# A change to a kernel

A Trainium2 kernel in raw Bass. Each change is traced through the code before it is run; then its result is given, and at the end why.

## The inputs

From the reference program:

~~~python
D_MODEL = 1024
BATCH = 1
SEQ = 256
DEPTH = 2
CHUNK = 64
EPS = 1e-6
N_A = DEPTH // 2
N_B = DEPTH - N_A
A_CHUNK = 128
A_DFF = 2 * D_MODEL
A_GROUPS = 8
A_GROUP_DIM = A_DFF // A_GROUPS
B_HEADS = 16
B_HEAD_DIM = D_MODEL // B_HEADS
N_LEFT_CHUNKS = 8
BAND = (N_LEFT_CHUNKS + 1) * CHUNK
MAX_REL = 256
ATTN_SCALE = B_HEAD_DIM ** -0.5
NEG_INF = -1e30
FFN_HIDDEN = -(-8 * D_MODEL // (3 * 256)) * 256
DEPTH_2 = 1
MEM_LEN = 256
HEAD_DIM = 64
NSA_HEADS = 8
NSA_KV_HEADS = 2
NSA_GROUP = NSA_HEADS // NSA_KV_HEADS
SB_HEADS = 8
MIX_WIDTH = (NSA_HEADS + SB_HEADS) * HEAD_DIM
CMP_LEN = 32
CMP_STRIDE = 16
CMP_HIDDEN = 256
SEL_BLOCK = 64
SEL_TOPK = 16
WINDOW = 512
Q_BLOCK = 128
ROT_DIM = HEAD_DIM // 4
ROPE_THETA = 500000.0
MEM_HEADS = 4
D_FF = 2816
NORM_EPS = 1e-6
NEG = -1e30
FORCE_SCORE = 1e4
KV_W = NSA_KV_HEADS * HEAD_DIM
IN_COLS = sum(IN_SPLITS)
_drawn_inputs = setup_inputs
def setup_inputs(seed=0):
    out = dict(first_inputs(seed))
    for name, value in second_inputs(seed + 1).items():
        if name != "x":
            out[name + "_2"] = value
    return out
def setup_inputs(seed=0):
    import zlib
    import numpy as np
    out = dict(_drawn_inputs(seed))
    spreads = {}
    factors = {'a_sgu_norm': 5.47,
     'kv_norm': 8.0,
     'b_norm': 8.0,
     'b_rel_bias': 5.303,
     'ffn_norm': 2.988,
     'nsa_q_norm_2': 8.0,
     'nsa_kc_norm_2': 8.0,
     'nsa_ks_norm_2': 8.0,
     'nsa_kw_norm_2': 8.0,
     'cmp_pos_k_2': 8.0,
     'cmp_pos_v_2': 3.128,
     'mem_x_norm_2': 8.0,
     'mem_kv_norm_2': 8.0,
     'mem_q_norm_2': 8.0,
     'mem_k_norm_2': 8.0,
     'ffn2_norm_2': 3.257}
    for name, (base, spread) in spreads.items():
        noise = np.random.default_rng([zlib.crc32(name.encode()), seed]).standard_normal(out[name].shape)
        drawn = base * np.exp(spread * noise) if base else spread * noise
        out[name] = __import__('jax').numpy.asarray(drawn.astype(out[name].dtype))
    for name, factor in factors.items():
        out[name] = (out[name] * factor).astype(out[name].dtype)
    return out
~~~

## The kernel

This version passes the check below. Parts that the changes do not touch are left out, as marked.

~~~python
import itertools
from contextlib import ExitStack
import concourse.bass as bass
import numpy as np
from concourse import mybir
ACT = mybir.ActivationFunctionType
ALU = mybir.AluOpType
AX = mybir.AxisListType
F32 = mybir.dt.float32
F32R = mybir.dt.float32r
I32 = mybir.dt.int32
D = 1024
# ... lines 13 to 30 left out
    def inc(self, name, *key, by=1):
        sem = self.sem(name)
        if self.counting:
            assert self.owner.setdefault(name, self.engine) is self.engine, name
            self.count[name] = self.count.get(name, 0) + by
            assert (name, key) not in self.value, (name, key)
            self.value[name, key] = self.count[name]
        return sem, by
# ... lines 39 to 44 left out
    def at(self, name, *key):
        return self.sem(name), 0 if self.counting else self.value[name, key]
# ... lines 47 to 96 left out
def flat(a):
    return a[:, :, :].rearrange("p a b -> p (a b)")
def half_of(parts, t):
    return [a[:, :, 128 * t:128 * t + 128] for a in parts]
def block(nc, io, out):
    ctx = ExitStack()
    sig = Signals(lambda name: ctx.enter_context(nc.semaphore(name)))
    at, inc, landed, also = sig.at, sig.inc, sig.landed, sig.also
    base = 16512
    K = 1024
# ... lines 107 to 113 left out
    xT = (mem("xThi", [128, 8, 256], F32R, o + 8 * K), mem("xTlo", [128, 8, 256], F32R, o + 16 * K))
# ... lines 115 to 118 left out
    ident = mem("ident", [128, 128], F32, o)
# ... lines 120 to 125 left out
    PS = [ctx.enter_context(nc.psum_tensor(f"ps{i}", [128, 512], F32)) for i in range(8)]
    GB, XB, DB = (0, 1), (2, 3), ((4, 5), (6, 7))
# ... lines 128 to 130 left out
    def stat(*key, n=1):
        if key not in columns:
            columns[key] = widths[0]
            widths[0] += n
            assert widths[0] <= 608
        return stats[:, columns[key]:columns[key] + n]
# ... lines 137 to 209 left out
    KT = put("KT", [128, 2, 256])
    kcT = put("kcT", [128, 30])
    vcmp = put("vcmp", [30, 64])
    rb, rb8 = put("rb", [128, 256]), put("rb8", [128, 256])
    SV = [put(f"SV{t}", [128, 512]) for t in range(2)]
    pe_ = put("pe", [128, 2, 16])
    H1 = put("H1", [30, 256])
    H1T = put("H1T", [128, 2, 30])
    w2 = put("w2", [128, 2, 2, 64])
    ZM = [put(f"zm{f}", [128, 2, 384]) for f in range(2)]
# ... lines 220 to 222 left out
    kraw = put("kraw", [30, 2, 64])
# ... lines 224 to 231 left out
    L = [put(f"L{f}", [128, 2, 384]) for f in range(4)]
# ... lines 233 to 241 left out
    def tensor(e):
        nth = itertools.count()
        take = lambda: next(nth)
# ... lines 245 to 248 left out
        def turn(bank, srcs, *key):
            for i, s in enumerate(srcs):
                m = e.transpose(PS[bank][:, 128 * i:128 * i + 128], s, ident[:, :])
            m.then_inc(*inc("turned", *key))
        def turn_x(S, t, h, bank):
            turn(bank, [x[t][:, 512 * h + 128 * i:512 * h + 128 * i + 128] for i in range(4)], "x", S, t, h)
        def used(*us):
            for u in us:
                also("product", "used", u)
        def project(key, bank, parts, pair, cols=512, kts=range(8), normed=None, last=False):
            n = units[pair[0]][1] // cols
            for kt in kts:
                u = pair[kt // n]
                if kt % n == 0 or kt == kts[0]:
                    e.wait_ge(*at("wlo", u))
                if normed and (kt % 4 == 0 or kt == kts[0]):
                    e.wait_ge(*at("xlo", *normed, kt // 4))
                b = [p[:, cols * (kt % n):cols * (kt % n + 1)] for p in slots[slot_of[u]]]
                m = three(PS[bank][:, 0:cols], [a[:, kt, :] for a in parts], b, kt == 0, kt == 7)
                if kt == 7:
                    m.then_inc(*inc("product", *key))
                    if last:
                        used(u)
                elif last and kt % n == n - 1:
                    m.then_inc(*inc("product", "used", u))
        def project_T(key, bank, parts, pair, first, done=()):
# ... lines 275 to 286 left out
        def down_bank(h, bank, parts, us, kts, first, last, fresh=False):
# ... lines 288 to 294 left out
        def sums_of_x1(S, banks, parts, us, kts, first, done):
# ... lines 296 to 298 left out
            down_bank(0, banks[0], parts, us, kts[n:], False, True).then_inc(*inc("product", "sum", S, 1, 0))
            yield
            down_bank(1, banks[1], parts, us, kts, first, True).then_inc(*inc("product", "sum", S, 1, 1))
# ... lines 302 to 308 left out
        def enter(S, before, tail, first, spare=DB[0]):
# ... lines 310 to 321 left out
        def gmlp():
# ... lines 323 to 325 left out
            e.wait_ge(*at("pool", "ident"))
# ... lines 327 to 393 left out
        def ffn(k, S, before, tail, hook=None, enter=enter):
# ... lines 395 to 443 left out
        def attention(tail):
# ... lines 445 to 465 left out
            def others():
# ... lines 467 to 470 left out
                for u in range(2):
                    for g0, g1 in ((0, 2), (2, 3)):
                        while len(wo) < g1:
                            wo.append(take())
                        for h in range(2):
                            for g in range(g0, g1):
# ... lines 477 to 480 left out
                                m = down_bank(h, O_banks[u][h], half_of(a_oT, u), wo, range(2 * g, 2 * g + 2), g == 0, False, fresh=u == 0 and h == 0)
                                if u and h:
                                    m.then_inc(*inc("product", "used", wo[g]))
# ... lines 484 to 540 left out
            wo.append(take())
            e.wait_ge(*at("aolo", 3))
            for h in range(2):
                down_bank(h, O_banks[0][h], half_of(a_oT, 0), wo, range(6, 8), False, True, fresh=h == 0).then_inc(*inc("product", "sum", "a", 0, h))
            return sums_of_x1("a", O_banks[1], half_of(a_oT, 1), wo, range(6, 8), False, wo[3:])
        def mem_keys():
            banks = XB[1], GB[0]
# ... lines 548 to 553 left out
            pair = [take(), take()]
            for t in range(2):
                e.wait_ge(*at("hid", "f2", 4, t))
                project(("mkv", t), GB[t], half_of(mT, t), pair, normed=("mem", t), last=t)
# ... lines 558 to 563 left out
        def mixer(tail):
            pair = [take(), take()]
            enter("m", "f2", tail, lambda kts: project(("A", 0), GB[0], half_of(xT, 0), pair, kts=kts, normed=("m", 0)))
            project(("A", 1), GB[1], half_of(xT, 1), pair, normed=("m", 1), last=True)
            pair = [take(), take()]
            for t in range(2):
                e.wait_ge(*at("E1", t))
                project(("Q", t), GB[t], half_of(xT, t), pair, last=t)
# ... lines 572 to 574 left out
            pair = [take(), take()]
            for t in range(2):
                e.wait_ge(*at("Qe", t))
                project(("B", t), GB[t], half_of(xT, t), pair, cols=280, last=t)
            def hidden(n, bank):
                pair = [take(), take()]
# ... lines 581 to 588 left out
                used(*pair)
            def turn_h1(n):
                e.wait_ge(*at("H1", n))
                e.wait_ge(*(at("qnT", 1) if n else at("CA", 0)))
                for i in range(2):
                    m = e.transpose(PS[2][:, 30 * i:30 * i + 30], H1[:, 128 * i:128 * i + 128], ident[0:30, 0:30])
                m.then_inc(*inc("turned", "h1", n))
# ... lines 596 to 602 left out
            def stick_scores(f, banks):
                e.wait_ge(*at("sTq", f // 2))
                for j in range(2):
                    if f > 1:
                        e.wait_ge(*at("zm", f - 2, j))
# ... lines 608 to 614 left out
            def turn_qk(t):
                e.wait_ge(*at("QKr", t))
                e.wait_ge(*(at("qnT", 0) if t else at("kraw")))
                turn(2, [QK[t][:, 2 * i:2 * i + 2, :].rearrange("p h d -> p (h d)") for i in range(4)], "q", t)
                e.wait_ge(*(at("KT", 0) if t else at("CA", 1)))
                turn(3, [QK[t][:, 8 + 2 * i:10 + 2 * i, :].rearrange("p h d -> p (h d)") for i in range(2)], "k", t)
            def nsa_scores(f, j):
                if f or j:
                    e.wait_ge(*at("nttr", *((f, 0) if j else (f - 1, 1))))
# ... lines 624 to 629 stand in the diff
                    k = kcT[p, 0:30] if what == "c" else KT[p, int(what == "w"), 0:128 * tq + 128]
                    m = e.matmul(PS[4 + bk][:, cols], q, k, start=True, stop=True)
                m.then_inc(*inc("product", "ns", f, j))
            def nsa_turn(f, j):
# ... lines 634 to 638 left out
                for i in range(2):
                    e.transpose(PS[3][:, 128 * i:128 * i + 128], a[:, 512 + 128 * i:640 + 128 * i], ident[:, :])
                for i, c in enumerate((768, 800)):
                    m = e.transpose(PS[3][0:30, 256 + 128 * i:384 + 128 * i], a[:, c:c + 30], ident[:, :])
                m.then_inc(*inc("turned", "n1", f, j))
            def stick_sums(f):
                for j in range(2):
                    ps, l = PS[6 + j], L[f][:, j, :]
                    if j == 0:
                        e.wait_ge(*at("tL", f))
                    e.wait_ge(*(at("zsum", f - 1, j) if f else at("zm", 3, j)))
# ... lines 650 to 653 left out
            def nsa_mix(f):
                for j in range(2):
                    d = nPT[j]
                    vs = [E1[t][:, 384 + 64 * j:448 + 64 * j] for t in range(2)]
                    vw = [E2[t][:, 128 + 64 * j:192 + 64 * j] for t in range(2)]
                    ps = PS[0][64 * j:64 * j + 64, 0:256]
                    steps = [[(vs[0], d[:, 512:640]), (vw[0], d[:, 640:768]), (vcmp[:, :], d[0:30, 768:896])],
                             [(vs[0], d[:, 0:128]), (vs[1], d[:, 128:256]), (vw[0], d[:, 256:384]), (vw[1], d[:, 384:512]), (vcmp[:, :], d[0:30, 896:1024])]]
                    e.wait_ge(*at("npt", f, j))
                    if j == 0:
                        e.wait_ge(*(at("olo", f - 1) if f else at("SV", 0)))
                        if f == 0:
                            e.wait_ge(*at("vcmp"))
                    for t in range(2):
                        for i, (w, v) in enumerate(steps[t]):
                            m = e.matmul(ps[:, 128 * t:128 * t + 128], w, v, start=i == 0, stop=i == len(steps[t]) - 1)
                    m.then_inc(*inc("product", "nmix", f, j))
            def stick_mix(f):
                e.wait_ge(*at("A", f))
                if f == 0:
                    e.wait_ge(*at("SV", 1))
                for j in range(2):
                    v = [SV[t][:, 64 * (2 * f + j):64 * (2 * f + j) + 64] for t in range(2)]
                    ps, a = PS[0][64 * j:64 * j + 64, 256:512], L[f][:, j, :]
# ... lines 678 to 681 left out
            pair = [take(), take()]
            for i in range(2):
                e.wait_ge(*at("E2", i))
                finish(project_T(("sk", i), GB[i], xT, pair, 256 * i, pair if i else ()))
            hidden(0, 4)
            pair = [take()]
            e.wait_ge(*at("sTk", 0))
            q = project_T(("sq", 0), GB[0], xT, pair, 0)
            ahead(q, 1)
            turn_h1(0)
            pair.append(take())
# ... lines 693 to 696 left out
            q = project_T(("sq", 1), GB[1], xT, pair, 256, pair)
            ahead(q, 2)
            stick_scores(0, (4, 5))
            stick_scores(1, (6, 7))
            finish(q)
# ... lines 702 to 719 stand in the diff
                    lhs = [a[:, :, 128 * t:128 * t + 128] for a in parts]
                    m = down_bank(h, MB[t][h], lhs, [wo.get(2 * which + i) for i in range(2)], fs, first and which == 0, last and which == 1, fresh)
                    if which == 0:
                        yield
                if last:
                    m.then_inc(*inc("product", "sum", "m", t, h))
                    used(*done)
                elif done:
                    m.then_inc(*inc("product", "used", done[0]))
                    used(*done[1:])
            for f in range(4):
                if f < 3:
                    nsa_scores(f + 1, 0)
# ... lines 733 to 739 left out
                if f < 3:
                    if f == 2:
                        wo.update({i: take() for i in (0, 2)})
                        e.wait_ge(*at("olo", 1))
                        early = out_steps(0, 0, range(0, 2), True, False, True)
                        next(early)
                    nsa_scores(f + 1, 1)
                else:
                    wo.update({i: take() for i in (1, 3)})
                    e.wait_ge(*at("olo", 2))
# ... lines 750 to 755 left out
            e.wait_ge(*at("olo", 3))
# ... lines 757 to 766 left out
        def to_mem(rest):
            def queries(t):
                project(("mq", t), 0, half_of(xT, t), wq, cols=256, normed=("c", t), last=t)
# ... lines 770 to 798 left out
            wq = [take()]
# ... lines 800 to 815 left out
            wo = [take()]
# ... lines 817 to 820 left out
            for h in range(2):
                down_bank(h, XB[h], half_of(moT, 0), wo, range(2), True, True, fresh=h == 0).then_inc(*inc("product", "sum", "c", 0, h))
            def tail():
# ... lines 824 to 829 left out
                for h in range(2):
                    m = down_bank(h, DB[1][h], half_of(moT, 1), wo, range(2), True, True)
                    m.then_inc(*inc("product", "sum", "c", 1, h))
                used(*wo)
# ... lines 834 to 856 left out
    def scalar(e):
        nth = itertools.count()
        def split(n=1):
            for _ in range(n):
                i = next(nth)
                if i < 4:
                    e.wait_ge(*at(f"raw{i // 2}{'ab'[i % 2]}", i))
                else:
                    e.wait_ge(*at(f"raw{(i - 2) % 3}a", i))
                if i == 27:
                    e.wait_ge(*at("product", "mix", 3, 1))
                elif i == 76:
                    e.wait_ge(*at("product", "aq", 3))
                elif i == 163:
                    e.wait_ge(*at("product", "smix", 3))
                elif i == 168:
                    e.wait_ge(*at("product", "sum", "m", 1, 1))
                elif slot_before[i] is not None:
                    e.wait_ge(*at("product", "used", slot_before[i]))
                hi = slots[slot_of[i]][0]
                e.activation(hi[:, 0:units[i][1]], raw_cols(i), ACT.Copy).then_inc(*inc("whi", i))
        def scaled_hi(S, t, h, parts=xT):
            e.wait_ge(*at("xmul", S, t, h))
            e.activation(parts[0][:, 4 * h:4 * h + 4, 128 * t:128 * t + 128], tmp[h][:, :, :], ACT.Copy).then_inc(*inc("xhi", S, t, h))
        def square_sum(S, t, src, cols=D):
            e.activation(junk[:, 0:cols], src, ACT.Square, accum_out=stat("ss", S, t)).then_inc(*inc("ssq", S, t))
        def squares(name, key, dst, src):
            e.activation(dst, src, ACT.Square).then_inc(*inc("sq", name, *key))
        def copy(dst, src, name, *key, scale=1.0):
            e.activation(dst, src, ACT.Copy, scale=scale).then_inc(*inc(name, *key))
# ... lines 887 to 897 left out
        def gmlp():
            e.wait_ge(*at("pool", "mhalf"))
            e.activation(stat("first use"), stat("mhalf"), ACT.Gelu)
# ... lines 901 to 913 left out
            for c in range(4):
                for t in range(2):
# ... lines 916 to 920 left out
                    e.activation(ub[t][:, :], PS[GB[t]][:, :], ACT.Gelu, scale=stat("r", "g", t)).then_inc(*inc("gelu", "v", c, t))
# ... lines 922 to 924 left out
                    copy(vparts[t][0][:, 512 * c:512 * c + 512], ub[t][:, :], "vhi", c, t)
                    if c == 3 and t:
                        e.wait_ge(*at("wslo", 0))
                    e.activation(junk[:, 0:512], ub[t][:, :], ACT.Square, accum_out=stat("vss", c, t)).then_inc(*inc("vsq", c, t))
                    if c == 3:
                        e.wait_ge(*at("wsm", t))
                        copy(flat(wsp[t][0]), junk[:, :], "wshi", t)
                split((3, 2, 2, 2)[c])
            def u_gelu(c, t):
                e.wait_ge(*at("product", "u", c, t))
                e.wait_ge(*(at("turned", "uv", c - 1, t) if c else at("vlo", 3, t)))
                e.activation(ub[t][:, :], PS[GB[t]][:, :], ACT.Gelu, scale=stat("r", "g", t)).then_inc(*inc("gelu", "u", c, t))
            def hi(c, t):
                e.wait_ge(*at("turned", "uv", c, t))
# ... lines 939 to 942 left out
                copy(flat(uvT[t][0]), PS[XB[1]][:, :], "uvhi", c, t)
# ... lines 944 to 952 left out
        def ffn(S, at_chunk, second):
            def gated(c, t):
# ... lines 955 to 959 left out
                e.activation(sil[t][:, :], PS[GB[t]][:, 0:256], ACT.Silu, scale=stat("r", S, t)).then_inc(*inc("silu", S, c, t))
            def hi(c, t):
                e.wait_ge(*at("turned", "hid", S, c, t))
                if c:
                    e.wait_ge(*at("product", "down", S, c - 1, t))
                copy(flat(hT[t][0]), PS[XB[t]][:, 0:256], "hidhi", S, c, t)
# ... lines 966 to 976 left out
        def attention():
# ... lines 978 to 980 left out
            def keep_v(g, t):
# ... lines 982 to 984 left out
                copy(a_v[t][:, 512 * g:512 * g + 512], PS[GB[t]][:, :], "av", g, t, scale=stat("r", "a", t))
# ... lines 986 to 994 left out
            def exps(g):
                nm, sm = stat("anm", g, n=8), stat("asm", g, n=8)
                for i in (0, 2):
                    e.wait_ge(*at("anm", g, i))
                    for j in (i, i + 1):
                        for c, cs in enumerate((slice(0, 256), slice(256, 384))):
                            k = 2 * j + c
                            m = e.activation(a_s[j][:, cs], a_s[j][:, cs], ACT.Exp, bias=nm[:, k:k + 1], accum_out=sm[:, k:k + 1])
                    m.then_inc(*inc("aexp", g, i))
            def turned_p(g, j):
                e.wait_ge(*at("turned", "ap", g, j))
                copy(flat(a_pT[1]), PS[XB[1]][:, 0:384], "apt1", g, j)
            for g in range(4):
# ... lines 1008 to 1016 left out
                copy(a_oT[0][:, 2 * g:2 * g + 2, :].rearrange("p a b -> p (a b)"), PS[7][:, :], "aohi", g)
            split(3)
        def mem_keys():
# ... lines 1020 to 1025 left out
            for t in range(2):
                e.wait_ge(*at("product", "mkv", t))
                e.wait_ge(*at("pool", "rstd", "mem", t))
                copy(kv[t][:, :], PS[GB[t]][:, 0:256], "mke", t, scale=stat("r", "mem", t))
                copy(vm[t][:, :], PS[GB[t]][:, 256:512], "vm", t, scale=stat("r", "mem", t))
# ... lines 1031 to 1035 left out
        def mixer():
# ... lines 1037 to 1039 left out
            def keep(t, dst, cols, name):
                e.wait_ge(*at("product", name[0] if name != "E1" and name != "E2" else {"E1": "A", "E2": "B"}[name], t))
                copy(dst, PS[GB[t]][:, 0:cols], name, t, scale=stat("r", "m", t))
            for t in range(2):
                e.wait_ge(*at("pool", "rstd", "m", t))
                keep(t, E1[t][:, :], 512, "E1")
                e.wait_ge(*at("E1", t))
# ... lines 1047 to 1054 stand in the diff
                    p = slice(64 * par, 64 * par + 64)
                    m = e.activation(CA[p, :, 64 * t:64 * t + 64], v[p, :, :, par], ACT.Copy)
                m.then_inc(*inc("CA", t))
                e.wait_ge(*at("product", "Q", t))
                copy(QK[t][:, 0:8, :].rearrange("p (f k) d -> p k f d", k=2), PS[GB[t]][:, :].rearrange("p (k f d) -> p k f d", k=2, f=4), "Qe", t, scale=stat("r", "m", t))
                e.activation(QK[t][:, 8:10, :].rearrange("p h d -> p (h d)"), E1[t][:, 256:384], ACT.Copy)
            def blocks(n):
                e.wait_ge(*at("Ff", n))
                copy(F[n][0][:, :, :], junk[:, 0:480].rearrange("p (j c) -> p j c", j=16), "Fhi", n)
            def hidden(n, bank):
                e.wait_ge(*at("product", "h1", n))
                if n:
                    e.wait_ge(*at("turned", "h1", 0))
                e.activation(H1[:, :], PS[bank][0:30, 0:256], ACT.Gelu_apprx_tanh).then_inc(*inc("H1", n))
            def turned_qk(t):
                cs = slice(128 * t, 128 * t + 128)
                e.wait_ge(*at("turned", "q", t))
# ... lines 1072 to 1082 stand in the diff
                keep(t, E2[t][:, :], 280, "E2")
                if not t:
                    split()
                e.wait_ge(*at("E2", t))
                copy(QK[t][:, 10:12, :].rearrange("p h d -> p (h d)"), E2[t][:, 0:128], "QKw", t)
# ... lines 1088 to 1093 left out
            split()
            hidden(0, 4)
            split()
            e.wait_ge(*at("kraw"))
# ... lines 1098 to 1116 stand in the diff
            def exps(f, j):
                nm, sm = stat("nnm", f, j, n=6), stat("nsm", f, j, n=6)
                e.wait_ge(*at("nnm", f, j))
                for n, (cs, *_) in enumerate(pieces):
                    m = e.activation(nsb[j][:, cs], nsb[j][:, cs], ACT.Exp, bias=nm[:, n:n + 1], accum_out=sm[:, n:n + 1])
                m.then_inc(*inc("nexp", f, j))
            def turned_p(f, j):
                d = nPT[j]
                e.wait_ge(*at("turned", "n0", f, j))
                e.activation(d[:, 0:512], PS[2][:, :], ACT.Copy)
                e.wait_ge(*at("turned", "n1", f, j))
                e.activation(d[:, 512:768], PS[3][:, 0:256], ACT.Copy)
                copy(d[0:30, 768:1024], PS[3][0:30, 256:512], "npt", f, j)
            for t in range(2):
                exps(0, t)
                e.wait_ge(*at("product", "sv", t))
                copy(SV[t][:, :], PS[GB[t]][:, :], "SV", t, scale=stat("r", "m", t))
            for f in range(4):
                if f:
                    e.wait_ge(*at("product", "nmix", f - 1, 0))
                turned_p(f, 0)
                if f < 3:
                    exps(f + 1, 0)
                e.wait_ge(*at("zsum", f, 1))
                e.activation(flat(L[f]), flat(ZM[f]), ACT.Exp).then_inc(*inc("A", f))
# ... lines 1142 to 1152 left out
        def to_mem():
            def queries(t):
                e.wait_ge(*at("product", "mq", t))
                e.wait_ge(*at("pool", "rstd", "c", t))
                copy(mq[t][:, :, :].rearrange("p h d -> p (h d)"), PS[0][:, 0:256], "mqe", t, scale=stat("r", "c", t))
                e.wait_ge(*at("mqe", t))
                squares("mq", (t,), junk[:, 0:256].rearrange("p (h d) -> p h d", h=4), mq[t][:, :, :])
            def turned_q(t):
                e.wait_ge(*at("turned", "mq", t))
                copy(mqT[:, :, 128 * t:128 * t + 128], PS[1][:, 0:256].rearrange("p (a b) -> p a b", a=2), "mqT", t, scale=0.125)
            def exps(t, banks):
                nm, sm, r = stat("mnm", t, n=4), stat("msm", t, n=4), stat("r", "mq", t, n=4)
                e.wait_ge(*at("mnm", t))
                for j in range(4):
                    m = e.activation(msb[t][:, j, :], PS[banks[j % 2]][:, 256 * (j // 2):256 * (j // 2) + 256], ACT.Exp,
                                     bias=nm[:, j:j + 1], scale=r[:, j:j + 1], accum_out=sm[:, j:j + 1])
                m.then_inc(*inc("mexp", t))
            def turned_p(t, banks):
                for f in range(2):
                    e.wait_ge(*at("turned", "mp", t, f))
                    if t:
                        e.wait_ge(*at("product", "mmix", 0, f))
                    copy(flat(mPT[f]), PS[banks[f]][:, :], "mpt", t, f)
            def hi(t, bank):
                e.wait_ge(*at("product", "mmix", t, 1))
                copy(half_of(moT, t)[0], PS[bank][:, 0:256].rearrange("p (a b) -> p a b", a=2), "mohi", t)
# ... lines 1179 to 1250 left out
    def vector(e):
        nth = itertools.count()
        def split(n=1):
            for _ in range(n):
                i = next(nth)
                hi, lo = slots[slot_of[i]]
                cols = units[i][1]
                e.wait_ge(*at("whi", i))
                e.tensor_tensor(lo[:, 0:cols], raw_cols(i), hi[:, 0:cols].bitcast(F32), ALU.subtract).then_inc(*inc("wlo", i))
        def scale(S, t, h, bank, g):
            if S == "aq":
                e.wait_ge(*(at("xlo", "aq", 0, h) if t else at("xlo", "a", 1, h)))
            else:
                e.wait_ge(*at("turned", "x", S, t, h))
            e.tensor_tensor(tmp[h][:, :, :], PS[bank][:, :].rearrange("p (k n) -> p k n", k=4),
                            g[:, 4 * h:4 * h + 4].unsqueeze(2).to_broadcast([128, 4, 128]), ALU.mult).then_inc(*inc("xmul", S, t, h))
# ... lines 1267 to 1270 left out
        def scaled(S, t, banks, g, parts=xT):
            for h in range(2):
                scale(S, t, h, banks[h], g)
            for h in range(2):
                scaled_lo(S, t, h, parts)
        def residual(S, t, h, bank, factor=1.0):
# ... lines 1277 to 1280 left out
            else:
                m = e.scalar_tensor_tensor(out=xs, in0=PS[bank][:, :], scalar=factor, in1=xs, op0=ALU.mult, op1=ALU.add)
            m.then_inc(*inc("res", S, t, h))
        def enter(S, before, banks, g, factor=1.0, spare=DB[0], late=None, whiten=None):
            for h in range(2):
                residual(before, 0, h, banks[0][h], factor)
            for h in range(2):
                scale(S, 0, h, XB[h], g)
                scaled_lo(S, 0, h, xT)
# ... lines 1290 to 1299 left out
        def gmlp():
# ... lines 1301 to 1309 left out
            for c in range(4):
                for t in range(2):
# ... lines 1312 to 1314 left out
                    if c == 3:
                        e.wait_ge(*at("pool", "vrstd", t))
                        e.wait_ge(*at("vsq", 3, t))
                        e.tensor_scalar(junk[:, :], flat(ws), stat("vr", t), None, op0=ALU.mult).then_inc(*inc("wsm", t))
# ... lines 1319 to 1322 left out
            def gate(c, t):
# ... lines 1324 to 1327 left out
                e.tensor_tensor(m, PS[XB[0]][:, :], gs[c % 2][:, :], ALU.mult).then_inc(*inc("spm", c, t))
# ... lines 1329 to 1349 left out
        def ffn(S, at_chunk):
            def gated(c, t):
                e.wait_ge(*at("silu", S, c, t))
                e.scalar_tensor_tensor(out=hid[t][:, :], in0=PS[GB[t]][:, 256:512], scalar=stat("r", S, t), in1=sil[t][:, :], op0=ALU.mult, op1=ALU.mult).then_inc(*inc("hid", S, c, t))
# ... lines 1354 to 1365 left out
        def rms_rows(S):
            for t in range(2):
# ... lines 1368 to 1370 left out
                e.tensor_copy(junk[:, 128 * t:128 * t + 128], stat("r", S, t).to_broadcast([128, 128])).then_inc(*inc("rrow", S, t))
        def rms_out(S, rb, rb8):
            for t in range(2):
                cs = slice(128 * t, 128 * t + 128)
                e.wait_ge(*at("turned", "rms", S, t))
                e.tensor_copy(rb[:, cs], PS[6 + t][:, 0:128]).then_inc(*inc("rb", S, t))
                e.wait_ge(*at("rb", S, t))
                e.tensor_scalar(rb8[:, cs], rb[:, cs], 0.125, None, op0=ALU.mult).then_inc(*inc("rb8", S, t))
        def attention():
# ... lines 1380 to 1387 left out
            def keys(g, what):
                dst, scale = (a_kT, a_rb) if what == "k" else (a_qT, a_rb8)
# ... lines 1390 to 1392 left out
                e.tensor_tensor(dst[g % 2][:, :, :], PS[GB[what == "q"]][:, :].rearrange("p (a b) -> p a b", a=2),
                                scale[:, :].unsqueeze(1).to_broadcast([128, 2, 256]), ALU.mult).then_inc(*inc(f"a{what}T", g))
            cols = ((slice(0, 256), slice(0, 256)), (slice(256, 384), slice(0, 128)))
            def scores(g):
                nm = stat("anm", g, n=8)
                for i in (0, 2):
                    mx = stat("amx", g, i, n=4)
# ... lines 1400 to 1408 left out
                    e.tensor_scalar(nm[:, 2 * i:2 * i + 4], mx, -1.0, None, op0=ALU.mult).then_inc(*inc("anm", g, i))
                    if g == 1 and i == 0:
                        split()
            def weights(g):
                sm, rc = stat("asm", g, n=8), stat("arc", g, n=8)
                for i in (0, 2):
# ... lines 1415 to 1417 left out
                    for j in (i, i + 1):
                        for c, (cs, _) in enumerate(cols):
                            m = e.tensor_scalar(a_s[j][:, cs], a_s[j][:, cs], rc[:, 2 * j + c:2 * j + c + 1], None, op0=ALU.mult)
                        m.then_inc(*inc("apn", g, j))
            def turned_p(g, j):
                e.wait_ge(*at("turned", "ap", g, j))
                e.tensor_copy(flat(a_pT[0]), PS[XB[0]][:, 0:384]).then_inc(*inc("apt0", g, j))
# ... lines 1425 to 1440 left out
        def mixer_angles():
# ... lines 1442 to 1451 left out
            done(e.tensor_tensor(ang[:, :, :, :], posf[:, :].unsqueeze(2).unsqueeze(3).to_broadcast(sh), freq[:, :].unsqueeze(1).unsqueeze(1).to_broadcast(sh), ALU.mult))
            for i in range(2):
                m = e.tensor_scalar(cyc[:, :, i, :], ang[:, :, i, :], 1.0 / (2 * np.pi), 0.25 * i, op0=ALU.mult, op1=ALU.add)
# ... lines 1455 to 1458 left out
            for c in TWO_PI:
                done(e.scalar_tensor_tensor(out=a, in0=w, scalar=-c, in1=a, op0=ALU.mult, op1=ALU.add))
# ... lines 1461 to 1464 left out
            e.tensor_scalar(cs_[:, :, 16:24], ang[:, :, 0, :], -1.0, None, op0=ALU.mult)
            e.tensor_copy(cs_[:, :, 24:32], ang[:, :, 0, :]).then_inc(*inc("cs"))
        def square_sums(name, key, n, rows=128, scratch=None):
            e.wait_ge(*at("sq", name, *key))
            e.tensor_reduce(stat("ss", name, *key, n=n)[0:rows], scratch, AX.X, ALU.add).then_inc(*inc("ss", name, *key))
        def head_norm(name, key, a, n, g, rows=128):
            r = stat("r", name, *key, n=n)[0:rows]
            e.wait_ge(*at("pool", "rstd", name, *key))
            e.tensor_tensor(a, a, r.unsqueeze(2).to_broadcast([rows, n, 64]), ALU.mult).then_inc(*inc("normed", name, *key))
            e.wait_ge(*at("normed", name, *key))
            return e.tensor_tensor(a, a, g, ALU.mult)
        def rope(name, key, a, n, cs, w, rows=128):
            sh = [rows, n, 8]
            e.wait_ge(*at("gained", name, *key))
            e.tensor_tensor(w[:, :, 0:8], a[:, :, 8:16], cs[:, 16:24].unsqueeze(1).to_broadcast(sh), ALU.mult)
            e.tensor_tensor(w[:, :, 8:16], a[:, :, 0:8], cs[:, 24:32].unsqueeze(1).to_broadcast(sh), ALU.mult).then_inc(*inc("crossed", name, *key))
            e.wait_ge(*at("crossed", name, *key))
            e.tensor_tensor(a[:, :, 0:16], a[:, :, 0:16], cs[:, 0:16].unsqueeze(1).to_broadcast([rows, n, 16]), ALU.mult).then_inc(*inc("turnd", name, *key))
            e.wait_ge(*at("turnd", name, *key))
            return e.tensor_tensor(a[:, :, 0:16], a[:, :, 0:16], w, ALU.add)
        def mem_keys():
            banks = XB[1], GB[0]
# ... lines 1487 to 1496 left out
            for t in range(2):
                e.wait_ge(*at("turned", "km", t))
                e.tensor_copy(kmT[:, :, 128 * t:128 * t + 128], PS[banks[t]][:, 0:256].rearrange("p (a b) -> p a b", a=2)).then_inc(*inc("kmT", t))
            yield
        def whiten(t):
            if t == 0:
                e.wait_ge(*at("gfin"))
            e.wait_ge(*at("turned", "x", "f2", t, 1))
            e.wait_ge(*at("pool", "rstd", "fin", t))
            e.scalar_tensor_tensor(out=x[t][:, :], in0=x[t][:, :], scalar=stat("r", "fin", t), in1=gfin[:, :], op0=ALU.mult, op1=ALU.mult).then_inc(*inc("white", t))
        def mixer():
# ... lines 1508 to 1529 left out
            def norm_qk(t):
# ... lines 1531 to 1536 left out
                e.wait_ge(*at("turned", "c", t))
                w = tmp[t][:, 0:2, :].rearrange("p a b -> p (a b)")[:, 0:192].rearrange("p (h d) -> p h d", h=12)
                rope("qk", (t,), a, 12, cs_[:, t, :], w).then_inc(*inc("QKr", t))
            def stick_T(what, i):
                dst, scale = (sT[0], rb8) if what == "q" else (sT[1], rb)
# ... lines 1542 to 1544 left out
                e.tensor_tensor(dst[:, 2 * i:2 * i + 2, :], PS[GB[i]][:, :].rearrange("p (a b) -> p a b", a=2),
                                scale[:, :].unsqueeze(1).to_broadcast([128, 2, 256]), ALU.mult).then_inc(*inc("sT" + what, i))
            def h1_T(n):
                e.wait_ge(*at("turned", "h1", n))
                e.tensor_copy(flat(H1T), PS[2][:, 0:60]).then_inc(*inc("H1T", n))
            def stick_z(f, banks):
                for j in range(2):
                    e.wait_ge(*at("product", "st", f, j))
# ... lines 1553 to 1558 stand in the diff
            flat_blocks(1)
            split(2)
            square_sums("qk", (0,), 12, scratch=qk_squares)
            stick_T("k", 0)
            square_sums("qk", (1,), 12, scratch=qk_squares)
            stick_T("k", 1)
            split()
            h1_T(0)
# ... lines 1567 to 1570 left out
            e.tensor_copy(kraw[:, 0, :], PS[2][0:30, 256:320]).then_inc(*inc("kraw"))
# ... lines 1572 to 1575 left out
            a = kraw[:, 0:1, :]
            e.wait_ge(*at("gkc"))
            head_norm("kc", (), a, 1, gkc[:, :].unsqueeze(1), 30).then_inc(*inc("gained", "kc"))
            rope("kc", (), a, 1, cs_[0:30, 2, :], kw_[:, :, :], 30).then_inc(*inc("kcr"))
            e.wait_ge(*at("kcr"))
            e.tensor_copy(kraw[:, 1, :], kraw[:, 0, :]).then_inc(*inc("key"))
            e.wait_ge(*at("pool", "masks"))
# ... lines 1583 to 1596 stand in the diff
                e.tensor_scalar(g, g, 1e38, 1.0, op0=ALU.min, op1=ALU.add).then_inc(*inc("gden", t))
                e.wait_ge(*at("gden", t))
                e.reciprocal(g, g).then_inc(*inc("gate", t))
            def nsa_max(f, j):
                mx, nm = stat("nmx", f, j, n=6), stat("nnm", f, j, n=6)
                e.wait_ge(*at("product", "ns", f, j))
                if f:
                    e.wait_ge(*at("turned", "n1", f - 1, j))
# ... lines 1605 to 1609 left out
                e.tensor_scalar(nm, mx, -1.0, 1e29, op0=ALU.mult, op1=ALU.min).then_inc(*inc("nnm", f, j))
            def nsa_weights(f, j):
                sm, rc = stat("nsm", f, j, n=6), stat("nrc", f, j, n=6)
# ... lines 1613 to 1620 left out
                e.tensor_tensor(rv, rv, G[:, :, 12 * j + 3 * f:12 * j + 3 * f + 3], ALU.mult).then_inc(*inc("nw3", f, j))
                e.wait_ge(*at("nw3", f, j))
                for n, (cs, *_) in enumerate(pieces):
                    m = e.tensor_scalar(nsb[j][:, cs], nsb[j][:, cs], rc[:, n:n + 1], None, op0=ALU.mult)
                m.then_inc(*inc("nw", f, j))
            def outs(f):
# ... lines 1627 to 1629 left out
                m.then_inc(*inc("olo", f))
            def sums(f):
                for j in range(2):
                    e.wait_ge(*at("product", "ss", f, j))
                    e.tensor_tensor(ZM[f][:, j, :], ZM[f][:, j, :], PS[6 + j][:, 0:384], ALU.subtract).then_inc(*inc("zsum", f, j))
            nsa_max(0, 0)
            nsa_max(0, 1)
            for f in range(4):
                e.wait_ge(*at("softplus", f))
                e.scalar_tensor_tensor(out=flat(L[f]), in0=flat(ZM[f]), scalar=0.0, in1=flat(L[f]), op0=ALU.max, op1=ALU.add).then_inc(*inc("tL", f))
# ... lines 1640 to 1656 left out
        def to_mem():
            def scores_max(t, banks):
                mx, nm = stat("mmx", t, n=4), stat("mnm", t, n=4)
# ... lines 1660 to 1665 left out
                e.tensor_tensor(nm, mx, stat("r", "mq", t, n=4), ALU.mult).then_inc(*inc("mnm", t))
            def weights(t):
                sm, rc = stat("msm", t, n=4), stat("mrc", t, n=4)
# ... lines 1669 to 1671 left out
                for f in range(2):
                    e.tensor_tensor(msb[t][:, 2 * f:2 * f + 2, :], msb[t][:, 2 * f:2 * f + 2, :], rc[:, 2 * f:2 * f + 2].unsqueeze(2).to_broadcast([128, 2, 256]), ALU.mult).then_inc(*inc("mw", t, f))
            def lo(t, bank):
                evac_lo(half_of(moT, t), PS[bank][:, 0:256].rearrange("p (a b) -> p a b", a=2), "mohi", "molo", t)
# ... lines 1676 to 1683 left out
            scale("c", 1, 0, DB[0][0], gain(7))
            residual("m", 1, 1, MB[1][1])
            scaled_lo("c", 1, 0, xT)
            scale("c", 1, 1, DB[0][1], gain(7))
            scaled_lo("c", 1, 1, xT)
# ... lines 1689 to 1717 left out
        gg = stat("gg", n=8)
        e.tensor_tensor(gg, gain(10), gain(5), ALU.mult).then_inc(*inc("gg"))
# ... lines 1720 to 1742 left out
    def gpsimd(e):
# ... lines 1744 to 1746 left out
        def rstd(S, *key, n=1, rows=128, width=1024, of="ssq", r="r"):
            ss, m, to = (stat(k, S, *key, n=n)[0:rows] for k in ("ss", "mean", r))
            h = stat("mhalf")[0:rows]
            e.wait_ge(*at(of, S, *key))
            done(e.tensor_scalar(m, ss, 1.0 / width, EPS, op0=ALU.mult, op1=ALU.add), "mean", S, *key)
# ... lines 1752 to 1755 left out
        def heads(name, key, n, rows=128):
            rstd(name, *key, n=n, rows=rows, width=64, of="ss")
        done(e.iota(iota_t[:, :], [[1, 128]], base=0, channel_multiplier=-1), "iota")
        done(e.tensor_scalar(ident[:, :], iota_t[:, :], 0.0, None, op0=ALU.is_equal), "ident")
# ... lines 1760 to 1772 left out
        def bias(g):
            e.wait_ge(*at(f"bias{g % 2}", g))
# ... lines 1775 to 1815 left out
    def sync(e):
# ... lines 1817 to 1832 left out
        def load_bias(g):
            e.wait_ge(*(at("attr", g - 2, 3) if g > 1 else at("res", "g", 1, 1)))
            src = bass.AP(tensor=io["rel"].tensor, offset=513 * 4 * g + 129, ap=[[1, 128], [513, 4], [1, 256]])
            e.dma_start(a_b[g % 2][:, :, :], src).then_inc(*landed(f"bias{g % 2}", g))
# ... lines 1837 to 1896 left out
        sig.engine = program
# ... lines 1898 to 1969 left out
~~~

## The check

Each version is built for the chip and then run in the instruction-level simulator with its race detector on. The run must end, and the outputs must be finite and agree with the reference within bounds. A version can fail by a data race, a semaphore race, a deadlock, NaN or inf, wrong values, a read of memory that it has not written, or a refusal by the build. The simulator fills memory that was never written with NaN and refuses most reads of bytes that still belong to an earlier tile.

## Change 1, to the kernel above

~~~diff
--- before.py
+++ after.py
@@ -624,6 +624,7 @@
                 else:
                     e.wait_ge(*at("zm", 2, 1))
                     e.wait_ge(*at("kcT"))
+                    e.wait_ge(*at("KT", 1))
                 p = slice(64 * j, 64 * j + 64)
                 for n, (_, bk, cols, tq, what) in enumerate(pieces):
                     q = qnT[p, f, 128 * tq:128 * tq + 128]
@@ -702,18 +703,22 @@
             turn_qk(0)
             hidden(1, GB[0])
             turn_qk(1)
+            e.wait_ge(*at("key"))
+            e.transpose(PS[1][:, 0:30], kraw[:, :, :].rearrange("p a b -> p (a b)"), ident[0:30, 0:30]).then_inc(*inc("turned", "key"))
             stick_scores(2, (4, 5))
             stick_scores(3, (6, 7))
+            pair = [take(), take()]
+            e.wait_ge(*at("H1", 1))
+            project(("sv", 0), GB[0], half_of(xT, 0), pair, kts=range(4))
             turn_h1(1)
-            e.wait_ge(*at("key"))
-            e.wait_ge(*at("KT", 1))
-            e.transpose(PS[3][:, 0:30], kraw[:, :, :].rearrange("p a b -> p (a b)"), ident[0:30, 0:30]).then_inc(*inc("turned", "key"))
+            e.wait_ge(*at("kcT"))
+            project(("sv", 1), GB[1], half_of(xT, 1), pair, kts=range(4))
+            nsa_scores(0, 0)
             compressed(1)
-            nsa_scores(0, 0)
-            pair = [take(), take()]
-            project(("sv", 0), GB[0], half_of(xT, 0), pair)
+            project(("sv", 0), GB[0], half_of(xT, 0), pair, kts=range(4, 8))
             nsa_scores(0, 1)
-            project(("sv", 1), GB[1], half_of(xT, 1), pair, last=True)
+            project(("sv", 1), GB[1], half_of(xT, 1), pair, kts=range(4, 8), last=True)
+            used(pair[0])
             wo = {}
             def out_steps(t, h, fs, first, last, fresh=False, done=()):
                 for which, parts in ((0, oT), (1, oS)):
@@ -1047,8 +1052,8 @@
                 e.wait_ge(*at("xlo", "m", 1, t))
                 copy(tmp[t][:, :, :].rearrange("p a (b d) -> p a b d", b=2),
                      E1[t][:, 0:256].rearrange("p (a d) -> p a d", a=4).unsqueeze(2).to_broadcast([128, 4, 2, 64]), "twice", t)
-            split(2)
-            for t in range(2):
+            for t in range(2):
+                split()
                 e.wait_ge(*at("turned", "c", t))
                 v = PS[XB[t]][:, :].rearrange("p (a b c) -> p a b c", a=4, c=2)
                 for par in range(2):
@@ -1072,11 +1077,6 @@
                 copy(qnT[:, :, cs], PS[2][:, :].rearrange("p (a b) -> p a b", a=4), "qnT", t, scale=0.125)
                 e.wait_ge(*at("turned", "k", t))
                 copy(KT[:, :, cs], PS[3][:, 0:256].rearrange("p (a b) -> p a b", a=2), "KT", t)
-            def absolute(f):
-                e.wait_ge(*at("zm", f, 1))
-                if f == 0:
-                    e.wait_ge(*at("product", "used", 152))
-                e.activation(flat(L[f]), flat(ZM[f]), ACT.Abs).then_inc(*inc("abs", f))
             blocks(0)
             split()
             for t in range(2):
@@ -1098,19 +1098,14 @@
             squares("kc", (), ksq[:, :, :], kraw[:, 0:1, :])
             split()
             turned_qk(0)
-            split()
-            absolute(0)
-            absolute(1)
+            split(2)
             hidden(1, 0)
             turned_qk(1)
-            split()
-            absolute(2)
-            absolute(3)
             for t in range(2):
                 e.activation(G[:, t, :], E2[t][:, 256:280], ACT.Exp, scale=-1.0).then_inc(*inc("gexp", t))
             for f in range(4):
-                e.wait_ge(*at("abs", f))
-                e.activation(flat(L[f]), flat(L[f]), ACT.Exp, scale=-1.0, bias=0.0).then_inc(*inc("spexp", f))
+                e.wait_ge(*at("minus", f))
+                e.activation(flat(L[f]), flat(L[f]), ACT.Exp, scale=1.0, bias=0.0).then_inc(*inc("spexp", f))
             for f in range(4):
                 e.wait_ge(*at("spexp", f))
                 e.activation(flat(L[f]), flat(L[f]), ACT.Ln, scale=1.0, bias=1.0).then_inc(*inc("softplus", f))
@@ -1553,6 +1548,11 @@
                     if f == 2 and j == 0:
                         e.wait_ge(*at("product", "st", 3, 1))
                     e.tensor_tensor(ZM[f][:, j, :], PS[banks[j]][:, 0:384], flat(strict), ALU.add).then_inc(*inc("zm", f, j))
+            def minus_abs(f):
+                if f == 0:
+                    e.wait_ge(*at("product", "used", 152))
+                e.wait_ge(*at("zm", f, 1))
+                e.scalar_tensor_tensor(out=flat(L[f]), in0=flat(ZM[f]), scalar=-1.0, in1=flat(ZM[f]), op0=ALU.mult, op1=ALU.min).then_inc(*inc("minus", f))
             flat_blocks(0)
             split()
             split()
@@ -1583,14 +1583,18 @@
             stick_z(0, (4, 5))
             stick_z(1, (6, 7))
             split()
-            h1_T(1)
+            minus_abs(0)
+            minus_abs(1)
             e.wait_ge(*at("turned", "key"))
-            e.tensor_copy(kcT[:, :], PS[3][:, 0:30]).then_inc(*inc("kcT"))
+            e.tensor_copy(kcT[:, :], PS[1][:, 0:30]).then_inc(*inc("kcT"))
             stick_z(2, (4, 5))
             stick_z(3, (6, 7))
+            split()
+            minus_abs(2)
+            minus_abs(3)
+            h1_T(1)
             e.wait_ge(*at("product", "cmp", 1))
             e.tensor_copy(vcmp[:, :], PS[2][0:30, 256:320]).then_inc(*inc("vcmp"))
-            split()
             for t in range(2):
                 g = G[:, t, :]
                 e.wait_ge(*at("gexp", t))
~~~

### Trace

1. The hunks, in order.
 - Tensor `nsa_scores`: new wait on `KT 1` before (0,0).
 - Tensor mixer: the key transpose moves before `stick_scores(2)` and goes to PS[1] instead of PS[3]. The two `sv` projections are split into kt 0..3 and kt 4..7 with other work between, `H1 1` and `kcT` waits are added, and so is `used(pair[0])`.
 - Scalar: `split(2)` before the CA loop becomes one `split()` per t.
 - Scalar: `absolute` is deleted.
 - Scalar: two splits now stand together before `hidden(1, 0)`, and the Exp over L[f] waits on `minus` with scale 1.0.
 - Vector: `minus_abs(f)` is added, writing L[f] from ZM[f].
 - Vector: `h1_T(1)` and the last `split()` move, and `kcT` reads PS[1][:, 0:30].

2. `KT 1`. The old key transpose waited on it because it wrote PS[3], which scalar reads as `KT`. The new transpose uses PS[1], so that reason is gone, but `nsa_scores` reads KT columns up to 256. The added wait covers this read. PS[3] is next written in `nsa_turn`, after `nsa_scores(0, 0)` on the same tensor queue, so that wait covers it too. `qnT 1` is waited on in `turn_h1(1)`, which precedes `nsa_scores(0, 0)`.

3. Who last used PS[1] before the key transpose? `project_T(("sq", 1), GB[1], ...)` writes it and vector `stick_T("q", 1)` reads it. The tensor wait on `sTq 1` is in `stick_scores(2)`, which now comes after the transpose. Does `key` cover the read?
 - The call `stick_T("q", 1)` is in a left-out line. Its place is bounded: `stick_z(2)` needs `st 2`, which needs `sTq 1`, and every vector line from `stick_z(0, (4, 5))` to `stick_z(2, (4, 5))` is printed without that call.
 - So it lies before `stick_z(0)`, and the lines from `a = kraw[:, 0:1, :]` through `key` to the mask wait are printed too. It therefore comes before the copy that increments `key`.
 - The Trainium skill's TensorE page describes the Vector queue as strict FIFO, and its VectorE page warns that a drain gap does not make a same-engine read of fresh data safe. Here the earlier instruction reads PSUM, and several instructions held by semaphores (`normed`, `gained`, `crossed`, `turnd`, `kcr`) stand between it and `key`. The read is over.

4. After the transpose, vector waits on `turned key`, copies PS[1] to `kcT`, and tensor waits on `kcT` before `project(("sv", 1), GB[1], ...)`. The bank is handed over in both directions. Transpose shape: kraw [30, 128] to [128, 30], which matches kcT.

5. PS[0]. `hidden(1, GB[0])` fills it, and scalar's Gelu reads it and increments `H1 1`. The new `e.wait_ge(*at("H1", 1))` stands before the first `sv 0` matmul.

6. Do the open accumulations survive?
 - `sv 0` starts at kt=0 and stops at kt=7. Between its halves come writes to PS[2] (`turn_h1`, `compressed`, whose `vcmp` is read from PS[2]), PS[1] (`sv 1`) and PS[4 + bk].
 - `sv 1` is open across PS[4 + bk], PS[2] and PS[0].
 - The skill's PSUM page gives `first_mm` a reach of one bank and the written quadrants, so neither partial sum loses its bits. `nsa_mix` writes PS[0] later, after its `SV 0` wait.

7. Unit accounting. A pair covers 8 kts at 512 columns, so n=4.
 - First calls, kt 0..3: wait on `wlo` of pair[0], no `used`, no product key.
 - Second calls, kt 4..7: wait on `wlo` of pair[1] at kt=4. At kt=7 the product key is incremented, and with `last` pair[1] is marked by `used(u)`.
 - The kt=3 branch that used to mark pair[0] no longer runs with `last`, so `used(pair[0])` is its only mark and no key is duplicated. It follows every reader of pair[0], so it is late but sound.
 - Takes keep their order: hidden(1), sv, wo.

8. Could the late mark stall scalar? After `turned_qk(1)` scalar runs gexp, spexp, softplus, exps and SV with no printed split before SV is done. Later splits follow `product sv 1`, after which tensor reaches the mark without help.

9. Scalar's `split(2)` before `hidden(1, 0)`. Could the second wait for something that needs scalar's Gelu? `nsa_max(0, 1)` needs `sv 0` complete and no vector split is printed between the last one and it, so the two are at latest the sv units. Their slots' former users are at most the hidden(1) pair. Tensor's `hidden(1)` needs `turn_qk(0)` (QKr 0, kraw), not the Gelu. No cycle.

10. Per-t split before CA. Scalar now waits on `product Q 0` before the second split. Is that split one of the Q weights? Counting back from sv[1] over the printed scalar splits puts the pair around the seventh and eighth units after the mixer's first. Q holds the second and third. Lines 1088 to 1093 are left out and could shift the count, but four splits there would be needed. On the printed lines it closes.

11. `minus_abs`. ZM is vector's own, waited on through `zm f,1`. (z·-1) min z = -|z|, and Exp at scale 1 equals the old Exp(-|z|). A masked -1e30 gives exp 0, and no inf. Operands are SBUF F32 [128, 768], both inputs the same tensor, legal for VectorE.
 - Memory of L: the `used 152` wait moved along for f=0. Splits before each pair of calls wait on `whi`, and `minus_abs(2)` follows `st 3 1`, after tensor's `hidden(1)` and `turn_qk(1)`. Scalar's Exp waits on `minus`, and `tL` waits on `softplus`.

12. Cycle check over vector and tensor.
 - Vector: z0, z1, split, minus 0 and 1 (`used 152`, which scalar formerly awaited before the Gelu, so no later than tensor's hidden(1)), `turned key`, kcT, z2, z3, split, minus 2 and 3, h1_T(1), `cmp 1`.
 - Tensor: key transpose, scores 2 and 3, sv0 first half (H1 1, sv[0]), turn_h1(1), kcT, sv1 first half, ns(0,0), compressed(1), sv0 second half.
 - `H1T 1` and `vcmp` need only earlier tensor items. `ns(0,1)` needs nsa_max(0,0), which follows `cmp 1`, already issued. The order advances throughout.

13. PS[2]: `turn_h1(1)` waits on `qnT 1`. The banks of `nsa_scores` keep their `zm 2 1` wait, after `stick_scores(3)`.

14. The riskiest new access is the write to PS[1] by the key transpose, closed by `e.wait_ge(*at("key"))` through vector's queue order. What stays open lies only in left-out lines: the exact place of some splits and any other user of `abs`. No printed line yields a failure, so a pass is forecast.

Verdict before the run: it passes the check (chance of passing: 79 in 100).

### Result

The version passed the check.

## Why change 1 passed

A near version failed with a data race:

~~~text
PsumBankConflict: PSUM bank conflict (core 0): Activation READ(ps3) and the earlier PE WRITE(ps3) both use PSUM bank 3, partitions 0-31, and nothing orders them: the earlier instruction is PE instruction #4511 and engine Activation is only synchronized with PE instructions through #4510.
Prior Instruction I-5461 :  PE Matmult wait:S[key]>=1 out=[dt.float32@ps3_set+256:[[512, 128], [1, 30]]] in=[dt.float32@ident_71_set:[[128, 30], [1, 30]], dt.float32@x_kraw_178_set:[[128, 30], [1, 128]]] start_tensor_calc=True stop_tensor_calc=True is_transpose=True tile_size=(32, 128) tile_position=(0, 0)  update:S[turned]++1
[cut]
~~~

From that version to this one (the hunks that bear on the fault; 3 others are left out):

~~~diff
--- before.py
+++ after.py
@@ -704,16 +705,18 @@
             turn_qk(1)
             e.wait_ge(*at("key"))
-            e.transpose(PS[3][:, 256:286], kraw[:, :, :].rearrange("p a b -> p (a b)"), ident[0:30, 0:30]).then_inc(*inc("turned", "key"))
+            e.transpose(PS[1][:, 0:30], kraw[:, :, :].rearrange("p a b -> p (a b)"), ident[0:30, 0:30]).then_inc(*inc("turned", "key"))
             stick_scores(2, (4, 5))
             stick_scores(3, (6, 7))
             pair = [take(), take()]
-            project(("sv", 0), GB[1], half_of(xT, 0), pair, kts=range(4))
+            e.wait_ge(*at("H1", 1))
+            project(("sv", 0), GB[0], half_of(xT, 0), pair, kts=range(4))
             turn_h1(1)
-            project(("sv", 1), GB[0], half_of(xT, 1), pair, kts=range(4))
+            e.wait_ge(*at("kcT"))
+            project(("sv", 1), GB[1], half_of(xT, 1), pair, kts=range(4))
             nsa_scores(0, 0)
             compressed(1)
-            project(("sv", 0), GB[1], half_of(xT, 0), pair, kts=range(4, 8))
+            project(("sv", 0), GB[0], half_of(xT, 0), pair, kts=range(4, 8))
             nsa_scores(0, 1)
-            project(("sv", 1), GB[0], half_of(xT, 1), pair, kts=range(4, 8), last=True)
+            project(("sv", 1), GB[1], half_of(xT, 1), pair, kts=range(4, 8), last=True)
             used(pair[0])
             wo = {}
@@ -1584,5 +1587,5 @@
             minus_abs(1)
             e.wait_ge(*at("turned", "key"))
-            e.tensor_copy(kcT[:, :], PS[3][:, 256:286]).then_inc(*inc("kcT"))
+            e.tensor_copy(kcT[:, :], PS[1][:, 0:30]).then_inc(*inc("kcT"))
             stick_z(2, (4, 5))
             stick_z(3, (6, 7))
~~~

The key transpose is where this could most easily have broken. The change drops `e.wait_ge(*at("KT", 1))` from in front of it and runs it straight after `turn_qk(1)`, when scalar may still be copying PS[3] for `KT`.

The near version wrote `PS[3][:, 256:286]` behind `key` alone. The message names a PE write of ps3+256 with `wait:S[key]>=1` (PE #4511) against an Activation read, with Activation synchronized only through #4510. The reader is likely the `KT` copy of t=1, whose `turned` wait would cover the preceding transposes. Disjoint columns do not help: the message and the Trainium skill's PSUM page both judge by bank and quadrant.

This version writes `PS[1][:, 0:30]`. The former reader of PS[1], vector's `stick_T("q", 1)`, comes before `key` on vector's in-order queue, with semaphore-held instructions between, so the `key` wait orders it. Vector then copies to `kcT`, and tensor's `kcT` wait precedes `sv 1` into GB[1]. `H1 1` likewise guards GB[0] before `sv 0`. The old `KT 1` wait also protected the read of KT; the line added in `nsa_scores` takes that over.

On a chip. No chip run of this version is shown, and a pass in the simulator leaves that open.

The trace in hindsight. The forecast was right. Steps 2 to 4 decided it: the key transpose no longer touches PS[3], and PS[1] is handed over by `key` and `kcT`. Step 9 has its bound reversed in "at latest the sv units": since `nsa_max(0, 1)` needs `sv 0` complete and scalar's `exps` waits on `nsa_max`, the last printed split before them is at earliest sv[1]. Step 10 is false in "four splits there would be needed": on its own premise that the last pair is sv, the second split before CA is the ninth unit counted from one and Q holds the third and fourth, so five are needed. Steps 8, 9 and 10 rested on left-out lines (later splits, `slot_before`, lines 1088 to 1093); step 6 on the unseen body of `compressed`; step 7 on unprinted unit widths. The pass settles for the simulator the doubts about split placement and any other user of `abs`.

To carry over. When a transpose or matmul moves ahead of a wait, list every engine still reading its PSUM bank, other columns included, and find the wait covering each. Then check which SBUF reads the moved wait also protected.
